# A change to a kernel

A Trainium2 kernel in raw Bass. Each change is traced through the code before it is run; then its result is given, and at the end why.

## The inputs

From the reference program:

~~~python
D_MODEL = 1024
BATCH = 1
SEQ = 1024
DEPTH = 2
RET_HEADS = 4
RET_DK = 128
RET_DV = 256
RET_CHUNK = 128
RET_THETA = 10000.0
DIL_HEADS = 8
DIL_HD = 64
DIL_PAIRS = ((128, 1), (512, 4), (2048, 16))
DIL_BLOCK = 128
ROPE_THETA = 500000.0
ROPE_DIMS = DIL_HD // 4
GDN_HEADS = 8
GDN_DK = 128
GDN_DV = 128
GDN_CHUNK = 64
GDN_CONV = 4
D_FF = 2816
FFN_CONV = 3
DN_ALPHA = (2.0 * DEPTH) ** 0.25
DN_BETA = (8.0 * DEPTH) ** -0.25
EPS = 1e-5
N_EVEN = (DEPTH + 1) // 2
N_ODD = DEPTH // 2
RET_QK_W = RET_HEADS * RET_DK
RET_V_W = RET_HEADS * RET_DV
DIL_W = DIL_HEADS * DIL_HD
EV_IN = 2 * RET_QK_W + 2 * RET_V_W + 3 * DIL_W
EV_MIX = RET_V_W + DIL_W
GDN_W = GDN_HEADS * GDN_DK
OD_IN = 4 * GDN_W + 2 * GDN_HEADS
kernel_name = "hybrid_retention_dilated_gdn_deepnorm"
F32 = jnp.float32
_drawn_inputs = setup_inputs
def setup_inputs(seed: int = 0) -> dict:
    key = jax.random.key(seed)
    ks = jax.random.split(key, 20)
    nrm = lambda kk, shape, scale: jax.random.normal(kk, shape, F32) * scale
    x = nrm(ks[0], (BATCH, SEQ, D_MODEL), 1.0)
    start = jax.random.randint(ks[1], (BATCH, 1), 0, 4096, dtype=jnp.int32)
    positions = start + jnp.arange(SEQ, dtype=jnp.int32)[None, :]
    ev_w_in = nrm(ks[2], (N_EVEN, D_MODEL, EV_IN), D_MODEL ** -0.5)
    ev_w_out = nrm(ks[3], (N_EVEN, EV_MIX, D_MODEL), EV_MIX ** -0.5 * DN_BETA)
    od_w_in = nrm(ks[4], (N_ODD, D_MODEL, OD_IN), D_MODEL ** -0.5)
    od_conv_w = nrm(ks[5], (N_ODD, GDN_CONV, 3 * GDN_W), GDN_CONV ** -0.5)
    od_a_log = jnp.log(jax.random.uniform(ks[6], (N_ODD, GDN_HEADS), F32, 1.0, 16.0))
    dt = jnp.exp(jax.random.uniform(ks[7], (N_ODD, GDN_HEADS), F32, math.log(1e-3), math.log(1e-1)))
    od_dt_bias = dt + jnp.log(-jnp.expm1(-dt))
    od_norm_w = 1.0 + nrm(ks[8], (N_ODD, GDN_DV), 0.02)
    od_w_out = nrm(ks[9], (N_ODD, GDN_W, D_MODEL), GDN_W ** -0.5 * DN_BETA)
    ffn_w_up = nrm(ks[10], (DEPTH, D_MODEL, 2 * D_FF), D_MODEL ** -0.5)
    ffn_conv_w = nrm(ks[11], (DEPTH, FFN_CONV, 2 * D_FF), FFN_CONV ** -0.5)
    ffn_conv_b = nrm(ks[12], (DEPTH, 2 * D_FF), 0.01)
    ffn_w_down = nrm(ks[13], (DEPTH, D_FF, D_MODEL), D_FF ** -0.5 * DN_BETA)
    ln1_g = 1.0 + nrm(ks[14], (DEPTH, D_MODEL), 0.02)
    ln1_b = nrm(ks[15], (DEPTH, D_MODEL), 0.01)
    ln2_g = 1.0 + nrm(ks[16], (DEPTH, D_MODEL), 0.02)
    ln2_b = nrm(ks[17], (DEPTH, D_MODEL), 0.01)
    return {"x": x, "positions": positions, "ev_w_in": ev_w_in, "ev_w_out": ev_w_out,
            "od_w_in": od_w_in, "od_conv_w": od_conv_w, "od_a_log": od_a_log,
            "od_dt_bias": od_dt_bias, "od_norm_w": od_norm_w, "od_w_out": od_w_out,
            "ffn_w_up": ffn_w_up, "ffn_conv_w": ffn_conv_w, "ffn_conv_b": ffn_conv_b,
            "ffn_w_down": ffn_w_down, "ln1_g": ln1_g, "ln1_b": ln1_b,
            "ln2_g": ln2_g, "ln2_b": ln2_b}
def setup_inputs(seed=0):
    import zlib
    import numpy as np
    out = dict(_drawn_inputs(seed))
    spreads = {}
    factors = {'od_norm_w': 24.525, 'ffn_conv_b': 8.0, 'ln1_b': 3.571, 'ln2_b': 3.768}
    for name, (base, spread) in spreads.items():
        noise = np.random.default_rng([zlib.crc32(name.encode()), seed]).standard_normal(out[name].shape)
        drawn = base * np.exp(spread * noise) if base else spread * noise
        out[name] = __import__('jax').numpy.asarray(drawn.astype(out[name].dtype))
    for name, factor in factors.items():
        out[name] = (out[name] * factor).astype(out[name].dtype)
    return out
~~~

## The kernel

This version passes the check below. Parts that the changes do not touch are left out, as marked.

~~~python
from contextlib import ExitStack
import numpy as np
import concourse.bass as bass
import concourse.mybir as mybir
from concourse.alu_op_type import AluOpType as ALU
P = 128
SEQ = 1024
D = 1024
TT = SEQ // P
KD = D // P
NB = 512
HALF_T = TT // 2
HALF = SEQ // 2
RET_HEADS, RET_DK, RET_DV = 4, 128, 256
# ... lines 15 to 23 left out
KF = D_FF // P
# ... lines 25 to 34 left out
class Scope:
# ... lines 36 to 38 left out
    def sbuf(self, name, shape, dt=F32, side=None):
        return self.ctx.enter_context(self.nc.sbuf_tensor(f"{self.prefix}_{name}", shape, dt, side=side))
    def psum(self, name, shape, dt=F32):
        return self.ctx.enter_context(self.nc.psum_tensor(f"{self.prefix}_{name}", shape, dt))
# ... lines 43 to 45 left out
    def clear(self):
        if self.sems:
            self.nc.clear_and_free_semaphores(self.sems)
# ... lines 49 to 54 stand in the diff
    def run(self, name, eng):
        if name in self.steps:
            self.steps[name](eng)
class Ahead:
    def __init__(self, sc, name, place, cuts, sources, n_in):
        self.place, self.sources = place, sources
        self.w_in = [sc.sem(f"{name}_w_in{s}") for s in range(n_in)]
        self.hi_ready = sc.sem(f"{name}_hi_ready")
# ... lines 63 to 69 left out
    def split_hi(self, act):
# ... lines 71 to 73 left out
        for cut in self.cuts:
            act.copy(hi[:, cut], raw[:, cut]).then_inc(self.hi_ready, 1)
    def split_lo(self, dve):
        hi, lo, raw = self.place
        for i, cut in enumerate(self.cuts):
            dve.wait_ge(self.hi_ready, i + 1)
            dve.tensor_tensor(lo[:, cut], raw[:, cut], f32(hi[:, cut]), ALU.subtract).then_inc(self.lo_ready, 1)
class AheadRows:
# ... lines 82 to 87 left out
    def split_hi(self, act):
        for s in range(2):
            act.wait_ge(self.a_in[s], 16)
            act.copy(self.hi[:, s], self.raw[:, s]).then_inc(self.weights.hi_ready, 1)
    def split_lo(self, dve):
        for s in range(2):
            dve.wait_ge(self.weights.hi_ready, s + 3)
# ... lines 95 to 100 left out
        self.rstd, self.power, self.ident, self.out, self.hi, self.raw = rstd, power, ident, out, hi, raw
        self.last = TT - 1
    def attach(self, sc, places):
        self.places = places
# ... lines 105 to 108 left out
        self.stored = sc.sem("late_stored")
# ... lines 110 to 157 left out
class FirstChunk:
    def __init__(self, nc, top, spare, below):
        W = RET_HEADS * RET_DK
# ... lines 161 to 168 left out
        self.factor = spare[:, 0:2 * RET_HEADS]
# ... lines 170 to 208 left out
        H = GDN_HEADS
# ... lines 210 to 220 left out
        H = GDN_HEADS
        sc.sbuf("first_chunk", [P, 10 * H * P + (LEVELS + 1) * BLK])
    def load_decay(self, sp, gc_rows):
        H = GDN_HEADS
# ... lines 225 to 233 left out
def project_tokens(nc, name, xhi, xlo, w, n_tiles, out, x_dram=None, beside=None, func=ACT.Copy,
                   stored=None, first=None, places=None):
    with ExitStack() as ctx:
        sc = Scope(nc, ctx, name)
        w_raw = sc.sbuf("w_raw", [P, KD, NB])
# ... lines 239 to 245 left out
        acc = sc.psum("acc", [P, 2, HALF_T, NB])
        w_in = first.w_in if first else [sc.sem(f"w_in{s}") for s in range(2)]
        hi_ready = first.hi_ready if first else sc.sem("hi_ready")
# ... lines 249 to 253 left out
        stored = stored or [sc.sem(f"stored{s}") for s in range(2)]
        KH = KD // 2
        if x_dram is not None:
            x_raw = sc.sbuf("x_raw", [P, KD, SEQ])
# ... lines 258 to 360 left out
        def _(pe):
            def products(n, first_tile):
                for h in range(2):
# ... lines 364 to 366 left out
                    for k in range(KD):
# ... lines 368 to 371 left out
                        for t in range(HALF_T):
# ... lines 373 to 375 left out
                            mm = pe.matmul(acc[:, h, t], xlo[:, k, tok], at(w_hi, k),
# ... lines 377 to 384 left out
                            other.run("pe_between", pe)
            pe.sem_inc(w_used, KD)
# ... lines 387 to 393 stand in the diff
    PLAIN = KD
    with ExitStack() as ctx:
        sc = Scope(nc, ctx, name)
# ... lines 397 to 399 left out
        with ExitStack() as shared:
            x_raw = Scope(nc, shared, name).sbuf("x_raw", [P, KD, SEQ])
# ... lines 402 to 404 left out
        acc = sc.psum("acc", [P, 2, HALF_T, NB])
# ... lines 406 to 410 left out
        hi_ready, lo_ready = sc.sem("hi_ready"), sc.sem("lo_ready")
# ... lines 412 to 415 left out
        added = sc.sem("added")
# ... lines 417 to 429 left out
        def banks(g, i):
            return acc[:, (g + i) % 2]
# ... lines 432 to 491 left out
        def _(pe):
# ... lines 493 to 504 left out
            def room(g, i, t):
# ... lines 506 to 509 left out
                if i == 0 and g > 0:
                    pe.wait_ge(added, 3 * HALF_T * (g - 1) + 2 * HALF_T + t + 1)
# ... lines 512 to 515 left out
                if i in (3, 5):
                    pe.wait_ge(added, 3 * HALF_T * g + (i // 2 - 1) * HALF_T + t + 1)
            def product(g, i):
# ... lines 519 to 522 left out
                for t in range(HALF_T):
                    room(g, i, t)
                    tok = slice(t * P, (t + 1) * P)
                    for k in range(KH):
# ... lines 527 to 529 left out
                        to, wh, wl = banks(g, i)[:, t], w_hi[:, p % 2, k], w_lo[:, p % 2, k]
                        pe.matmul(to, hi[:, tok], wh, start=(opens and k == 0), stop=False, skip_group_check=not opens)
# ... lines 532 to 543 stand in the diff
                act.wait_ge(x_in[h][k], 16)
                act.copy(xhi[:, k, toks[h]], x_raw[:, k, toks[h]]).then_inc(x_hi_ready, 1)
# ... lines 546 to 550 left out
            def split_hi(g, i):
# ... lines 552 to 562 left out
                for k in range(KH):
                    act.copy(w_hi[:, p % 2, k], source(i)[:, k]).then_inc(hi_ready, 1)
            def keep(g, i):
# ... lines 566 to 576 left out
                for t in range(HALF_T):
                    act.wait_ge(prod_done, HALF_T * p + t + 1)
                    act.copy((u2 if i == 2 else stage)[:, t], banks(g, i)[:, t]).then_inc(copied, 1)
            for k in range(KD):
                if k % KH == 0:
                    act.wait_ge(w_in[k // KH], 16)
                act.copy(w_hi[:, k // KH, k % KH], raw_left[:, k // KH, k % KH]).then_inc(hi_ready, 1)
# ... lines 584 to 611 left out
        def _(dve):
# ... lines 613 to 646 left out
            def add(g, i):
                p = ORDER * g + i
                for t in range(HALF_T):
                    if i == 1:
                        kept, made, side = stage, ORDER * g + 1, 1
                        dve.wait_ge(copied, 4 * HALF_T * g + t + 1)
                    elif i == 4:
                        kept, made, side = stage, ORDER * g + 3, 3
                        dve.wait_ge(copied, 4 * HALF_T * g + 2 * HALF_T + t + 1)
                    else:
                        kept, made, side = u2, ORDER * g + 5, 5
# ... lines 658 to 660 left out
            for k in range(KD):
                dve.wait_ge(hi_ready, k + 1)
# ... lines 663 to 698 left out
            dve.wait_ge(left_stored, 16 * GROUPS)
            chunk.rotate(dve)
        @block.gpsimd
        def _(pool):
# ... lines 703 to 709 stand in the diff
    LAST = KF - 1
    with ExitStack() as ctx:
        sc = Scope(nc, ctx, kept.prefix + "_tiles")
        c, conv, h = (x_raw[:, 2 * n:2 * n + 2] for n in range(3))
        sums = x_raw[:, 6:8].rearrange("p a (k n) -> p (a k) n", n=P).rearrange("p (i k) n -> p i k n", k=KH)
        taps = kept.sbuf("taps", [P, KF, 2, FFN_CONV + 1])
        kept.sbuf("align", [P, 16])
# ... lines 717 to 719 left out
        acc = sc.psum("acc", [P, 2, 2, SEQ])
# ... lines 721 to 731 left out
        hi_done, lo_done = sc.sem("hi_done"), sc.sem("lo_done")
        prod_done = sc.sem("prod_done")
        u1_done, u2_done, u3_done, u4_done = (sc.sem(f"u{n}_done") for n in range(1, 5))
        c11_done, c12_done, c21_done, c22_done = (kept.sem(f"c{e}_done") for e in (11, 12, 21, 22))
        tap_done = kept.sem("tap_done")
        tap_added = kept.sem("tap_added")
        gate_done = kept.sem("gate_done")
        up_done = kept.sem("up_done")
        h_done = kept.sem("h_done")
        SUMMED = (2, 1, 3)
        W = KF - PLAIN
# ... lines 743 to 758 left out
        def result(m, i):
            return bank[:, (ORDER * m + i) % 8]
# ... lines 761 to 824 left out
        def _(pe):
# ... lines 826 to 839 left out
            def product(m, i):
# ... lines 841 to 849 left out
                if i == 2 and m > 0:
                    pe.wait_ge(u2_done, m)
# ... lines 852 to 882 left out
            for g in range(2):
                for f in range(2):
                    pe.wait_ge(x_lo_done, 2 * f + 2)
                    for k in range(KD):
                        mm = pe.matmul(acc[:, 0, g, toks[f]], whole_hi[0][:, g, k], xlo[:, k, toks[f]], start=False,
                                       stop=(k == KD - 1))
                mm.then_inc(whole_done, 1)
            whole(1, [(g, 1, range(KH)) for g in range(2)]
                  + [(0, 0, range(KD)), (0, 1, range(KH, KD)), (1, 0, range(KD)), (1, 1, range(KH, KD))])
# ... lines 892 to 897 stand in the diff
                for g in range(2):
                    act.wait_ge(whole_done, 2 * j + g + 1)
# ... lines 900 to 906 left out
                    act.copy(c[:, g], acc[:, j, g]).then_inc(evicted, 1)
# ... lines 908 to 910 left out
            def first_difference_hi(k):
                act.wait_ge(t_summed, 4 * k + 4)
                act.copy(xhi[:, k, toks[1]], piece(0, k)).then_inc(t_hi_done, 1)
# ... lines 914 to 923 left out
            def keep_first(m):
# ... lines 925 to 927 left out
                act.copy(u1[:], result(m, 0)).then_inc(u1_done, 1)
# ... lines 929 to 931 left out
            act.copy(whole_hi[1], w_raw[:, 1]).then_inc(first_hi, 1)
# ... lines 933 to 1120 left out
def project_out(nc, name, a, k_tiles, w, resid, gain, bias, ident, out, hi=None, place=None,
                first=None, following=None, rows=None, a_stored=None, lead=None, raw=None, spread=False, more=None):
    with ExitStack() as ctx:
        sc = Scope(nc, ctx, name)
        w_raw = sc.sbuf("w_raw", [P, 2, D])
# ... lines 1126 to 1150 left out
        acc = sc.psum("acc", [P, HALF_T, 2, NB])
# ... lines 1152 to 1155 left out
        hi_ready = first.hi_ready if first else sc.sem("hi_ready")
# ... lines 1157 to 1172 left out
        stored = sc.sem("stored")
# ... lines 1174 to 1199 left out
        def beside(t):
# ... lines 1201 to 1264 left out
        def _(act):
            if lead:
                lead.run("scalar", act)
            if first and not rows:
                for s in range(2):
                    act.wait_ge(step_done, s + 1)
                    act.copy(a_hi[:, s], a_part(s, s, 0)).then_inc(hi_ready, 1)
            for hf in range(2):
                with act.Fori(1 if first and hf == 0 else 0, KP - hf * ENDING // 2) as i:
                    for s in range(2):
# ... lines 1275 to 1278 left out
                        act.copy(a_hi[:, s], a_part(2 * i + s, s, hf)).then_inc(hi_ready, 1)
                        act.wait_ge(w_in[s], 16 * (hf * KP + i) + 16)
                        act.copy(w_hi[:, s], w_raw[:, s]).then_inc(hi_ready, 1)
            for e in range(ENDING):
                if e in (0, 3):
                    act.wait_ge(step_done, 2 * k_tiles - ENDING + 1 + e // 2)
                a_from, w_from, a_landed, w_landed, count = raws(e)
                if a_landed:
                    act.wait_ge(a_landed, count)
                act.copy(parts(e)[0], a_from).then_inc(hi_ready, 1)
                act.wait_ge(w_landed, count)
                act.copy(parts(e)[2], w_from).then_inc(hi_ready, 1)
# ... lines 1291 to 1304 left out
                    act.copy(hi[:, :, t * P:(t + 1) * P], turned_ps(PLACE[t] if more else t))
                    act.copy(raw[:, :, t * P:(t + 1) * P], turned_ps(PLACE[t] if more else t)).then_inc(raw_copied, 1)
# ... lines 1307 to 1312 stand in the diff
                else:
                    pe.wait_ge(lo_ready, 2 * step + 6)
                for t in range(HALF_T):
# ... lines 1316 to 1318 left out
                    for aa, ww in ((a_hi, w_hi), (a_hi, w_lo), (a_lo, w_hi)):
                        for n in range(2):
                            mm = pe.matmul(acc[:, t, n], aa[:, s, tok], ww[:, s, n * NB:(n + 1) * NB],
# ... lines 1322 to 1489 left out
def project_heads(nc, name, a, w, resid, gain, bias, ident, out, hi, raw, place, first, following, held, a_held):
# ... lines 1491 to 1494 left out
    with ExitStack() as ctx:
        sc = Scope(nc, ctx, name)
        w_raw = sc.sbuf("w_raw", [P, 2, D])
# ... lines 1498 to 1509 left out
        acc = sc.psum("acc", [P, HALF_T, 2, NB])
# ... lines 1511 to 1525 left out
        stored = sc.sem("stored")
# ... lines 1527 to 1540 left out
        def _(sp):
# ... lines 1542 to 1558 left out
            for t in range(OWN - 1):
                sp.wait_ge(finished, t + 1)
                sp.dma_start(out[t * P:(t + 1) * P, :], y[:, t]).then_inc(stored, 16)
            sp.wait_ge(stored, 16 * (OWN - 1))
        @block.scalar
        def _(act):
# ... lines 1565 to 1570 left out
            def split_w(step):
                i = step - 2
                act.wait_ge(w_in[i % 2], 16 * (i // 2 + 1))
                act.copy(weights(step)[0], w_raw[:, i % 2]).then_inc(w_hi_done, 1)
            def hold_a(e):
                act.copy(a_held_hi[:, e], a[:, ENDING + e, HALF:SEQ]).then_inc(held_hi_done, 1)
            for step in range(STEPS):
# ... lines 1578 to 1583 left out
                if step == 6:
                    following.split_hi(act)
            for t in range(EARLY):
                act.wait_ge(turned, t + 1)
                act.copy(hi[:, :, t * P:(t + 1) * P], turned_ps(t))
# ... lines 1589 to 1594 stand in the diff
                    pe.wait_ge(first.lo_ready, step + 1)
                else:
# ... lines 1597 to 1711 left out
ROT = ROT_A + ROT_B
# ... lines 1713 to 1721 left out
def rotary_tables(sc, positions, inv_freq, cos, sin):
# ... lines 1723 to 1734 left out
    count = [0]
# ... lines 1736 to 1793 left out
def retention(nc, hp, hp_stored, mask_dram, chunk_decay, ident, cos, sin, a, dil_q, dil_k, chunk):
    H, W = RET_HEADS, RET_HEADS * RET_DK
# ... lines 1796 to 1799 left out
    with ExitStack() as ctx:
        sc = Scope(nc, ctx, "ret")
        chunk.place(sc)
        qk, prod, vg, scaled, factor = chunk.qk, chunk.prod, chunk.vg, chunk.scaled, chunk.factor
# ... lines 1804 to 1818 left out
        t_ps = bank[:, 0:3].rearrange("p b n -> p (b n)").rearrange("p (h t) -> p h t", t=P)
# ... lines 1820 to 1825 left out
        dq_turned, dq_copied = sc.sem("dq_turned"), sc.sem("dq_copied")
# ... lines 1827 to 1840 left out
        y_done = sc.sem("y_done")
        y_turned = sc.sem("y_turned")
        y_copied = sc.sem("y_copied")
# ... lines 1844 to 1956 left out
        def _(pe):
# ... lines 1958 to 1961 left out
            def output(n):
                pe.wait_ge(y_done, 8 + 4 * n + 4)
                for c in range(2 * H):
# ... lines 1965 to 1970 stand in the diff
                for h in range(2 * H):
                    pe.transpose(t_ps[:, h], rot[s][:, h], ident[:])
                pe.wait_ge(scaled_done, 2 + n + 1)
                for h in range(H):
                    mm = pe.transpose(t_ps[:, 2 * H + h], scaled[:, h], ident[:])
# ... lines 1976 to 1983 left out
                pe.wait_ge(masked, 1 + n)
                pe.wait_ge(dk_copied, n)
# ... lines 1986 to 1991 stand in the diff
                mm.then_inc(dq_turned, 1)
                if prev:
                    output(n - 1)
                pe.wait_ge(masked, 1 + n + 1)
                for c in range(NBH // 4):
                    mm = pe.transpose(s_ps[:, c], small[:, s, (NBH // 4 + c) * P:(NBH // 4 + c + 1) * P], ident[:])
                mm.then_inc(dk_turned, 1)
                pe.wait_ge(y_done, 8 + 4 * n)
                for h in range(H):
                    v = vg[:, s, h * RET_DV:(h + 1) * RET_DV]
                    pe.matmul(o_ps[:, h], feat[:, 2 * H + h], state[:, s, h], start=True, stop=False)
# ... lines 2003 to 2009 stand in the diff
            act.sem_inc(y_copied, 2)
            act.sem_inc(gate_ready, 1)
            for part in range(3):
                act.wait_ge(hp_stored[part], hp_stores[part])
            def output(n):
                act.wait_ge(y_turned, 1 + n + 1)
                act.copy(a[:, 0:2 * H, ds(n * P, P)], t_ps[:, 0:2 * H]).then_inc(y_copied, 1)
            def body(n, s, prev, one, two):
                act.wait_ge(vg_in[s], 8 * (n - s) + 16)
                act.wait_ge(y_done, 4 * n + 4)
# ... lines 2020 to 2022 left out
                act.copy(feat[:], t_ps).then_inc(feat_ready, 1)
                act.wait_ge(dq_turned, n + 1)
                act.mul(dil_q[:, :, ds(n * P, P)], t_ps[:, 2 * H:3 * H], DIL_HD ** -0.5).then_inc(dq_copied, 1)
# ... lines 2026 to 2029 left out
                if two:
                    act.wait_ge(cos_done, 2 * n + 2)
                    act.wait_ge(sin_done, 2 * n + 2)
                    act.dma_start(qk[:, s], hp[ds((n + 2) * P, P), 0:2 * W]).then_inc(qk_in[s], 16)
# ... lines 2034 to 2065 left out
def dilated(nc, hp, masks, ident, parts, q_t, k_t, a):
    V0 = RET_IN + 2 * DIL_W
    H, K0 = DIL_HEADS, RET_HEADS * RET_DV // P
# ... lines 2069 to 2071 left out
    with ExitStack() as ctx:
        sc = Scope(nc, ctx, "dil")
# ... lines 2074 to 2091 left out
        pt_ps = bank[:, 6:8].rearrange("p b (h t) -> p (b h) t", t=P)
        y_ps = [bank[:, (t + 2) % 8].rearrange("p (c t) -> p c t", t=P) for t in range(TT)]
        v_in = [sc.sem(f"v_in{s}") for s in range(4)]
        stored = [sc.sem(f"stored{s}") for s in range(2)]
# ... lines 2096 to 2117 left out
        y_done = sc.sem("y_done")
        y_turned = sc.sem("y_turned")
        y_copied = sc.sem("y_copied")
# ... lines 2121 to 2144 left out
        def _(sp):
# ... lines 2146 to 2152 left out
            def gather(place, c, t0, t1):
                for s in range(2):
                    sp.wait_ge(stored[s], 16 * (place + 1) * (TT // 2))
# ... lines 2156 to 2178 left out
        def _(pe):
# ... lines 2180 to 2193 left out
            def turn_probs(u, high):
                for h in range(H // 2):
                    for b in range(0 if has_before(u) else 1, 2):
# ... lines 2197 to 2203 stand in the diff
                if u > 0:
                    pe.wait_ge(high_copied, u)
# ... lines 2206 to 2220 left out
                        pe.matmul(o_ps[:, h], probs_t[:, 2 * h], v_window(u - 1, h), start=True, stop=False)
                    mm = pe.matmul(o_ps[:, h], probs_t[:, 2 * h + 1], v_window(u, h), start=not has_before(u), stop=True)
# ... lines 2223 to 2235 stand in the diff
                for h in range(H // 2 * high, H // 2 * (high + 1)):
                    if h % 4 == 0:
# ... lines 2238 to 2240 left out
            def copy_probs(u, high):
                act.wait_ge(pt_high if high else pt_low, u + 1)
                half = slice(H, 2 * H) if high else slice(0, H)
                act.copy(own(probs_t[:, half], has_before(u)), own(pt_ps, has_before(u))
# ... lines 2245 to 2259 left out
            for t in range(0, TT, 2):
                act.wait_ge(y_turned, t + 1)
                act.copy(a[:, K0:K0 + KC, t * P:(t + 1) * P], y_ps[t]).then_inc(y_copied, 1)
# ... lines 2263 to 2350 left out
def conv_tokens(nc, name, xhi, xlo, x_raw, w_raw, w, taps_dram, ident, n_tiles, feat, out, sumsq, first, places, following, stored, late):
    QK, Q = 2 * GDN_HEADS, GDN_HEADS
    KH = KD // 2
    PLAIN = 2
    ORDER = 7
    BANKS = 6
    PAIRS = n_tiles // 2
    W = PAIRS - PLAIN
    LAST = PAIRS - 1
    SUMMED = (2, 1, 3)
    with ExitStack() as ctx:
        sc = Scope(nc, ctx, name)
        c, conv, rows = (x_raw[:, 2 * n:2 * n + 2] for n in range(3))
        rows = rows.rearrange("p s (t n) -> p s t n", n=P)
# ... lines 2365 to 2384 left out
        hi_done, lo_done = sc.sem("hi_done"), sc.sem("lo_done")
        prod_done = sc.sem("prod_done")
        u1_done, u2_done, u3_done, u4_done = (sc.sem(f"u{n}_done") for n in range(1, 5))
        c11_done, c12_done, c21_done, c22_done = (sc.sem(f"c{e}_done") for e in (11, 12, 21, 22))
# ... lines 2389 to 2414 left out
        def result(m, i):
            return bank[:, (ORDER * m + i + 2) % BANKS]
# ... lines 2417 to 2422 left out
        def _(sp):
            def load_raw(j):
                sp.dma_start(w_raw[:, j % 2], w[2 * j:2 * j + 2].rearrange("g p k n -> p g k n")).then_inc(raw_in[j % 2], 16)
# ... lines 2426 to 2430 left out
            sp.dma_start(taps[:], taps_dram).then_inc(taps_in, 16)
# ... lines 2432 to 2438 left out
            for m in range(W):
                for j in range(2 * m + 2, 2 * m + 4):
                    store_feat(j)
                if m + 2 < W:
                    sp.wait_ge(lo_done, ORDER * (m + 1))
                    load_raw(m + 4)
            sp.wait_ge(lo_done, ORDER * W)
            sp.wait_ge(prod_done, ORDER * (W - 1) + 3)
            following.load(sp)
# ... lines 2448 to 2450 left out
        def _(pe):
            def whole_part(j, g, f, ks, opening, last):
                for k in ks:
                    for ww, xx in ((whole_hi, xhi), (whole_hi, xlo), (whole_lo, xhi)):
                        mm = pe.matmul(whole(j, g, f), ww[j][:, g, k], xx[:, k, toks[f]],
                                       start=(opening and k == ks[0] and ww is whole_hi and xx is xhi),
# ... lines 2457 to 2465 stand in the diff
                    pe.wait_ge(u4_done, m)
                if m > 0 and i == 2:
# ... lines 2468 to 2473 left out
                if m > 0 and i == 5:
                    pe.wait_ge(c21_done, m)
# ... lines 2476 to 2527 left out
            for m in range(W):
                for i in range(ORDER):
# ... lines 2530 to 2532 left out
                    if i == 3:
# ... lines 2534 to 2541 stand in the diff
                act.wait_ge(whole_done, 2 * j + g + 1)
# ... lines 2543 to 2551 left out
            def first_difference_hi(k):
                act.wait_ge(t_summed, 4 * k + 4)
                act.copy(xhi[:, k, toks[1]], piece(0, k)).then_inc(t_hi_done, 1)
# ... lines 2555 to 2564 left out
            def keep_first(m):
# ... lines 2566 to 2568 left out
                act.copy(u1[:], result(m, 0)).then_inc(u1_done, 1)
            def last_tap(j, g):
# ... lines 2571 to 2576 left out
                else:
                    act.wait_ge(c22_done, j - PLAIN + 1)
                    act.wait_ge(c21_done, j - PLAIN + 1)
# ... lines 2580 to 2659 left out
        def _(dve):
# ... lines 2661 to 2763 left out
            for m in range(W):
# ... lines 2765 to 2787 left out
                else:
                    following.split_lo(dve)
# ... lines 2790 to 2794 left out
        if late:
            @block.gpsimd
            def _(pool):
# ... lines 2798 to 2804 stand in the diff
        sc = Scope(nc, ctx, name)
        b11, b21 = (sc.sbuf(f"raw{n}", [P, KH, NB]) for n in (11, 21))
        kept = sc.sbuf("kept", [P, HALF_T, NB])
# ... lines 2808 to 2811 left out
        acc = sc.psum("acc", [P, 2, HALF_T, NB])
        w_in = {n: sc.sem(f"w_in{n}") for n in (11, 21, 12, 22)}
        hi_ready, lo_ready = sc.sem("hi_ready"), sc.sem("lo_ready")
# ... lines 2815 to 2817 left out
        added = sc.sem("added")
# ... lines 2819 to 2831 left out
        def banks(p):
            return acc[:, (0, 1, 0, 1, 0, 1, 0)[p]]
# ... lines 2834 to 2837 left out
        def _(sp):
# ... lines 2839 to 2841 left out
            for i, (h, n, place) in enumerate(((0, 0, stage), (1, 1, stage), (0, 1, kept), (1, 0, stage))):
                sp.wait_ge(gated, HALF_T * (i + 1))
                sp.dma_start(rows(h, n), place[:]).then_inc(stored[h], 16)
                if i == 0:
                    sp.wait_ge(prod_done, HALF_T * 3)
                    sp.wait_ge(hi_ready, KH * 3)
# ... lines 2848 to 2858 left out
        def _(pe):
            def room(p, t):
                if p in (2, 4, 6):
                    pe.wait_ge(copied, (p // 2 - 1) * HALF_T + t + 1)
                if p in (3, 5):
                    pe.wait_ge(added, (p // 2 - 1) * HALF_T + t + 1)
            def product(p, t):
# ... lines 2866 to 2868 left out
                for k in range(KH):
                    if t == 0:
                        if p == 0:
                            pe.wait_ge(first.lo_ready, k + 1)
# ... lines 2873 to 2875 left out
                    to, wh, wl = banks(p)[:, t], w_hi[p % 2][:, k], w_lo[p % 2][:, k]
                    pe.matmul(to, hi[:, tok], wh, start=(opens and k == 0), stop=False, skip_group_check=not opens)
                    pe.matmul(to, hi[:, tok], wl, start=False, stop=False, skip_group_check=not opens)
                    mm = pe.matmul(to, lo[:, tok], wh, start=False, stop=(k == KH - 1), skip_group_check=not opens)
                mm.then_inc(prod_done, 1)
            for p in range(ORDER):
                for t in range(HALF_T):
                    product(p, t)
                    if p == 0 and t == 1:
                        other.run("pe_early", pe)
                    if p == 0 and t == 2:
# ... lines 2887 to 2892 stand in the diff
                if p >= 2:
                    act.wait_ge(prod_done, HALF_T * (p - 1))
                if p in (1, 5):
                    act.wait_ge(w_in[21 if p == 1 else 22], 16)
                for k in range(KH):
                    if p in (2, 3, 4, 6):
                        act.wait_ge(w_summed, {3: 1, 2: 2, 4: 3, 6: 4}[p])
                    act.copy(w_hi[p % 2][:, k], source(p)[:, k]).then_inc(hi_ready, 1)
            def keep(p, tiles):
# ... lines 2902 to 2904 left out
                if p == 4:
                    act.wait_ge(stored[0], 32)
                for t in tiles:
                    act.wait_ge(prod_done, HALF_T * p + t + 1)
                    act.copy((kept if p == 2 else stage)[:, t], banks(p)[:, t]).then_inc(copied, 1)
            def silu(i):
                place = kept if i == 2 else stage
                if i == 3:
                    act.wait_ge(stored[1], 32)
                for t in range(HALF_T):
                    if i < 3:
                        act.wait_ge(added, HALF_T * i + t + 1)
                        act.activation(place[:, t], place[:, t], ACT.Silu).then_inc(gated, 1)
                    else:
                        act.wait_ge(prod_done, HALF_T * 6 + t + 1)
                        act.activation(place[:, t], banks(6)[:, t], ACT.Silu).then_inc(gated, 1)
            for h in range(2):
                act.sem_inc(stored[h], 16)
# ... lines 2923 to 2978 left out
def project_decay(sc, lent, xhi, xlo, w_dram, a_log, dt_bias, upper, ident, gates, sumsq, gc_rows):
    H = GDN_HEADS
    beta, g, gc, exp_rest, exp_all, c, cc, k_len, q_eps = gates
    w_raw = sc.sbuf("w_raw", [P, KD, 2 * H])
# ... lines 2983 to 2988 left out
    rows = sc.sbuf("rows", [4 * H, SEQ])
# ... lines 2990 to 2994 left out
    acc = sc.sbuf("acc", [P, TT, 2 * H])
# ... lines 2996 to 3070 left out
    count = [0]
# ... lines 3072 to 3133 left out
    first = -((r // 2 == j // 2) & (r < j)).astype(np.float32)
# ... lines 3135 to 3140 left out
def delta_rule(nc, feat, kv, gc_rows, gate_dram, norm_w, upper, ident, gates, gate_stored, kv_stored, a, following, chunk):
    H = GDN_HEADS
# ... lines 3143 to 3147 left out
    with ExitStack() as ctx:
        sc = Scope(nc, ctx, "gdn")
        chunk.place(sc)
        x, x_t, gc_row, first, joins = chunk.x, chunk.x_t, chunk.gc_row, chunk.first, chunk.joins
# ... lines 3152 to 3181 left out
        fours = [bank[:, i].rearrange("p (h t) -> p h t", t=P) for i in range(8)]
        halves = bank[:].rearrange("p b (e h t) -> p b e h t", h=HG, t=BLK)
        t_ps, d_ps, e_ps, first_ps = ([halves[:, b + q, e] for q in range(2)] for b, e in ((0, 0), (2, 0), (2, 1), (2, 1)))
# ... lines 3185 to 3205 left out
        o_done, y_copied = sc.sem("o_done"), sc.sem("y_copied")
        o_squared, o_summed, o_norm_step = sc.sem("o_squared"), sc.sem("o_summed"), sc.sem("o_norm_step")
        weighted, gated_done, y_done = sc.sem("weighted"), sc.sem("gated_done"), sc.sem("y_done")
# ... lines 3209 to 3258 left out
        def _(pe):
# ... lines 3260 to 3332 left out
            def outputs(n, q):
# ... lines 3334 to 3339 left out
                else:
                    pe.wait_ge(y_copied, 2 * (n - 1) + q + 1)
# ... lines 3342 to 3353 left out
            def turn_out(n):
                pe.wait_ge(y_done, H * (n + 1))
# ... lines 3356 to 3361 left out
                for h in range(H):
                    mm = pe.transpose(c_both[:, h], gated[:, h], ident[:])
                mm.then_inc(y_turned, 1)
            def key_values(n, q):
                pe.wait_ge(k_d_done, H * (n + 1))
                pe.wait_ge(v_copied, 2 * n + q + 1)
                pe.wait_ge(attn_done, 2 * (n + 1) + q + 1)
# ... lines 3369 to 3378 stand in the diff
            for n in range(TT):
                more = n + 1 < TT
# ... lines 3381 to 3411 left out
                if more:
                    for q in range(2):
# ... lines 3414 to 3420 stand in the diff
                s = m % 2
                act.wait_ge(gc_in[s], 16 * (m // 2) + 16)
# ... lines 3423 to 3429 left out
            def copy_y(n):
                for q in range(2):
# ... lines 3432 to 3435 left out
                    act.copy(group(y, q), d4_ps[q]).then_inc(y_copied, 1)
                act.wait_ge(y_copied, 2 * n + 2)
# ... lines 3438 to 3455 left out
            def finish_outputs(n):
                act.wait_ge(gated_done, n + 1)
                act.wait_ge(o_norm_step, 2 * n + 2)
                for h in range(H):
                    act.activation(gated[:, h], gated[:, h], ACT.Copy, scale=o_norm[:, h:h + 1]).then_inc(y_done, 1)
# ... lines 3461 to 3678 left out
def build(nc, t, out):
# ... lines 3680 to 3692 left out
        sc = Scope(nc, ctx, name)
# ... lines 3694 to 3703 left out
        sc = Scope(nc, ctx, name)
# ... lines 3705 to 3712 left out
        sc = Scope(nc, ctx, name)
# ... lines 3714 to 3717 left out
    def up_weights(ctx, name):
        with ExitStack() as shared:
            w_raw = Scope(nc, shared, name).sbuf("w_raw", [P, 2, 2, KD, P])
        with ExitStack() as shared:
            a_held = [Scope(nc, shared, name).sbuf(f"a_{part}_held", [P, KD // 2, HALF], F32R) for part in ("hi", "lo")]
        sc = Scope(nc, ctx, name)
# ... lines 3724 to 3729 left out
    with ExitStack() as top_ctx:
# ... lines 3731 to 3737 left out
        hp_stored = [top.sem(f"hp_stored{s}") for s in range(3)]
        h_stored = [[top.sem(f"h{layer}_stored{s}") for s in range(2)] for layer in range(2)]
        ident = top.sbuf("ident", [P, P])
        upper = top.sbuf("upper", [P, P])
        load_constants(nc, [(ident, t["ident"]), (upper, t["upper"])])
# ... lines 3743 to 3745 left out
        with ExitStack() as inner:
            tables = Scope(nc, inner, "even_rot")
            cos = tables.sbuf("cos", [P, TT, ROT], side="right")
            sin = tables.sbuf("sin", [P, TT, ROT], side="right")
            with ExitStack() as even_x_ctx:
# ... lines 3751 to 3757 stand in the diff
            w_raw, split, _ = up_weights(ctx, "ffn0")
            turned_ctx = ctx.enter_context(ExitStack())
# ... lines 3760 to 3762 left out
            retention(nc, hp, hp_stored, t["ret_mask"], chunk_decay, ident, cos, sin, mixed, dil_q, dil_k, chunk)
        dilated(nc, hp, t["dil_masks"], ident, parts, dil_q, dil_k, mixed)
        turned_ctx.close()
        one, two = weight_place(places_ctx, "one"), weight_place(places_ctx, "two")
        up_first = first_up(top, "ffn0_up", t["ffn_up0"], two)
        hi, lo, more = split_operand(x_ctx, "ffn0_x", True)
        late = project_out(nc, "even_out", mixed, EV_MIX // P, k_rows(t["ev_w_out"]), t["x"],
                           t["ln1_g"][0:1], t["ln1_b"][0:1], ident, x1, hi, place=one, following=up_first,
                           raw=mixed[:, 0:KD], more=more)
        down_first = first_rows(top, "ffn0_down", t["ffn_down0"], two)
# ... lines 3773 to 3779 stand in the diff
            qkv_first = Ahead(top, "odd_qkv", one, 2, [t["od_w_qkv"][j].rearrange("p k n -> p (k n)") for j in range(2)], 2)
            gate_first = Ahead(top, "odd_gate", one, KD // 2,
                               [t["od_w_gate"][0, :, 0:KD // 2].rearrange("p k n -> p (k n)")], 2)
            late = project_out(nc, "ffn0_down", None, KF, k_rows(t["ffn_down0"]), x1, t["ln2_g"][0:1], t["ln2_b"][0:1],
                               ident, x2, x2_hi, place=two, first=down_first, following=qkv_first,
                               rows=rows, a_stored=h_stored[0], lead=rest, raw=mixed[:, 0:KD], more=more)
            differences = conv_tokens(nc, "odd_qkv", x2_hi, x2_lo, mixed[:, 0:KD], w_raw, t["od_w_qkv"], t["od_taps"], ident, 3 * GDN_W // P,
                        feat, kv, sumsq, qkv_first, (one, two), gate_first, kv_stored, late)
            ctx.close()
            chunk = DeltaFirst(nc, top)
            project_gate(nc, "odd_gate", x2_hi, x2_lo, differences, t["od_w_gate"], gate,
# ... lines 3791 to 3797 stand in the diff
        mixed = Scope(nc, top_ctx, "odd").sbuf("mixed", [P, KD, SEQ])
        delta_rule(nc, feat, kv, gc_rows, gate, t["od_norm_w"], upper, ident,
                   gates, gate_stored, kv_stored, mixed, out_first, chunk)
        w_raw, split, a_held = up_weights(top_ctx, "ffn1")
        two = weight_place(top_ctx, "four")
        up_first = first_up(top, "ffn1_up", t["ffn_up1"], two)
        x_ctx = top_ctx.enter_context(ExitStack())
        hi, lo, held = held_operand(x_ctx, "ffn1_x")
        late = project_heads(nc, "odd_out", mixed, k_rows(t["od_w_out"]), x2, t["ln1_g"][1:2], t["ln1_b"][1:2],
                             ident, x3, hi, mixed, one, out_first, up_first, held, a_held)
        down_first = first_rows(top, "ffn1_down", t["ffn_down1"], two)
# ... lines 3809 to 3815 stand in the diff
def load_constants(nc, pairs):
    with ExitStack() as ctx:
# ... lines 3818 to 3855 left out
def kernel(**inputs):
# ... lines 3857 to 3865 left out
    result = run_bass_kernel_spmd(nc, [feeds], core_ids=[0])
    return result.results[0]["out_y"].reshape(1, SEQ, D)
~~~

## The check

Each version is built for the chip and then run in the instruction-level simulator with its race detector on. The run must end, and the outputs must be finite and agree with the reference within bounds. A version can fail by a data race, a semaphore race, a deadlock, NaN or inf, wrong values, a read of memory that it has not written, or a refusal by the build. The simulator fills memory that was never written with NaN and refuses most reads of bytes that still belong to an earlier tile.

## Change 1, to the kernel above

~~~diff
--- before.py
+++ after.py
@@ -49,6 +49,9 @@
             self.nc.all_engine_barrier()
 def f32(ap):
     return ap.bitcast(F32)
+def keep_busy(pe, to, ident, count):
+    for _ in range(count):
+        pe.matmul(to, ident[:], ident[:], start=True, stop=True)
 class Beside:
     def __init__(self, **steps):
         self.steps = steps
@@ -387,7 +390,7 @@
             products(0, True)
             with pe.Fori(1, n_tiles) as n:
                 products(n, False)
-def project_pairs(nc, name, xhi, xlo, w, n_tiles, out, x_dram, beside, stored, chunk, factor, cos, sin):
+def project_pairs(nc, name, xhi, xlo, w, n_tiles, out, x_dram, beside, stored, chunk, factor, cos, sin, ident):
     KH = KD // 2
     ORDER = 7
     GROUPS = (n_tiles - 1) // 2
@@ -532,12 +535,17 @@
                         pe.matmul(to, hi[:, tok], wl, start=False, stop=False, skip_group_check=not opens)
                         mm = pe.matmul(to, lo[:, tok], wh, start=False, stop=(k == KH - 1), skip_group_check=not opens)
                     mm.then_inc(prod_done, 1)
+            keep_busy(pe, acc[:, 1, 3, 0:P], ident, 40)
+            pe.wait_ge(hi_ready, 1)
+            keep_busy(pe, acc[:, 1, 3, 0:P], ident, 8)
             for h in range(2):
                 for k in range(KD):
                     plain(h, k)
             for g in range(GROUPS):
                 for i in range(ORDER):
                     product(g, i)
+            pe.wait_ge(added, 3 * HALF_T * GROUPS)
+            keep_busy(pe, banks(GROUPS - 1, ORDER - 2)[:, 3, 0:P], ident, 11)
         @block.scalar
         def _(act):
             def split_x(h, k):
@@ -703,7 +711,7 @@
             pool.wait_ge(lo_ready, PLAIN + KH * (ORDER * GROUPS - 1))
             chunk.sines(pool, sin)
             chunk.scale(pool)
-def ffn_up(nc, kept, xhi, xlo, x_raw, w_raw, w, taps_dram, h_dram, h_stored, first, places, following, rows, late=None):
+def ffn_up(nc, kept, xhi, xlo, x_raw, w_raw, w, taps_dram, h_dram, h_stored, first, places, following, rows, ident, late=None):
     KH = KD // 2
     PLAIN = 2
     ORDER = 7
@@ -892,6 +900,8 @@
             for m in range(W):
                 for i in range(ORDER):
                     product(m, i)
+            pe.wait_ge(c21_done, W - 1)
+            keep_busy(pe, result(W, 0)[:, 0:P], ident, 12)
         @block.scalar
         def _(act):
             def evict(j):
@@ -1307,6 +1317,10 @@
         @block.tensor
         def _(pe):
             pe.sem_inc(step_done, 2)
+            if not first:
+                keep_busy(pe, acc[:, HALF_T - 1, 1, 0:P], ident, 48)
+                pe.wait_ge(hi_ready, 2)
+                keep_busy(pe, acc[:, HALF_T - 1, 1, 0:P], ident, 8)
             def products(step, s, hf, opening, last):
                 if first and opening and hf == 0:
                     pe.wait_ge(lo_ready, 7)
@@ -1589,6 +1603,7 @@
                 act.copy(raw[:, :, t * P:(t + 1) * P], turned_ps(t)).then_inc(raw_copied, 1)
         @block.tensor
         def _(pe):
+            keep_busy(pe, acc[:, HALF_T - 1, 1, 0:P], ident, 8)
             def operands_ready(step):
                 pe.wait_ge(a_lo_done, step + 1)
                 if step < 2:
@@ -1965,6 +1980,8 @@
                     mm = pe.transpose(t_ps[:, c], y[:, c // 2, (c % 2) * P:(c % 2 + 1) * P], ident[:])
                 mm.then_inc(y_turned, 1)
             def body(n, s, prev, one, two):
+                if not prev:
+                    keep_busy(pe, t_ps[:, 0], ident, 4)
                 pe.wait_ge(rot_done, 2 + 2 * n + 2)
                 pe.wait_ge(y_copied, n + 1)
                 pe.wait_ge(dq_copied, n)
@@ -1986,6 +2003,8 @@
                 for h in range(H):
                     mm = pe.matmul(s_ps[:, h], feat[:, H + h], feat[:, h], start=True, stop=True)
                 mm.then_inc(scores_done, 1)
+                if not prev:
+                    keep_busy(pe, t_ps[:, 2 * H], ident, 14)
                 pe.wait_ge(qk_rot, 2 + 2 * n + 2)
                 for c in range(NBH // 4):
                     mm = pe.transpose(t_ps[:, 2 * H + c], small[:, s, c * P:(c + 1) * P], ident[:])
@@ -2003,7 +2022,10 @@
                     mm = pe.matmul(o_ps[:, h], scores[:, h], v, start=False, stop=True)
                 mm.then_inc(o_done, 1)
             by_chunks(pe, body)
+            pe.wait_ge(dq_copied, TT)
+            keep_busy(pe, t_ps[:, 2 * H], ident, 38)
             output(TT - 1)
+            keep_busy(pe, t_ps[:, 2 * H], ident, 8)
         @block.scalar
         def _(act):
             act.sem_inc(squared, 4)
@@ -2197,7 +2219,9 @@
                         mm = pe.transpose(pt_ps[:, 2 * h + b], probs[:, u % 2, high * (H // 2) + h, b * P:(b + 1) * P],
                                           ident[:])
                 mm.then_inc(pt_high if high else pt_low, 1)
+            keep_busy(pe, pt_ps[:, 0], ident, 16)
             score(0)
+            keep_busy(pe, pt_ps[:, 0], ident, 16)
             score(1)
             for u in range(UNITS):
                 pe.wait_ge(exp_done, 8 * u + 4)
@@ -2223,13 +2247,17 @@
                 mm.then_inc(o_done, 1)
             pe.wait_ge(maxed, 8 * UNITS)
             for t in range(TT):
-                pe.wait_ge(y_done, t + 1)
                 if t == TT - 2:
                     pe.wait_ge(o_copied, 2 * UNITS)
+                if t >= TT - 2:
+                    keep_busy(pe, y_ps[TT - 1][:, 0], ident, 36)
+                pe.wait_ge(y_done, t + 1)
                 flat = y[:, t].rearrange("p h e -> p (h e)")
                 for c in range(KC):
                     mm = pe.transpose(y_ps[t][:, c], flat[:, c * P:(c + 1) * P], ident[:])
                 mm.then_inc(y_turned, 1)
+            pe.wait_ge(y_copied, 1)
+            keep_busy(pe, y_ps[0][:, 0], ident, 6)
         @block.scalar
         def _(act):
             def exps(u, high):
@@ -2457,9 +2485,13 @@
                                        stop=(last and k == ks[-1] and ww is whole_lo))
                 return mm
             def product(m, i):
-                pe.wait_ge(lo_done, ORDER * m + i + 1)
+                if m > 0 or i > 0:
+                    pe.wait_ge(lo_done, ORDER * m + i + 1)
                 if m == 0 and i < 6:
                     pe.wait_ge(evicted, (2, 2, 3, 3, 4, 4)[i])
+                if m == 0 and i == 0:
+                    keep_busy(pe, result(0, 0)[:, 0:P], ident, 22)
+                    pe.wait_ge(lo_done, 1)
                 if m > 0 and i == 0:
                     pe.wait_ge(u2_done, m)
                 if m > 0 and i == 1:
@@ -2534,8 +2566,11 @@
                         turn_tile(2 * m + 2)
                     if i == 6:
                         turn_tile(2 * m + 3)
+            pe.wait_ge(u2_done, W)
             for g in range(2):
+                keep_busy(pe, result(W, 0)[:, 0:P], ident, (40, 20)[g])
                 turn_tile(2 * LAST + g)
+            keep_busy(pe, result(W, 0)[:, 0:P], ident, 10)
         @block.scalar
         def _(act):
             def evict(j, g):
@@ -2798,7 +2833,7 @@
                 late.root(pool)
         return t_hi, t_lo
 def project_gate(nc, name, xhi, xlo, differences, w, out, beside, stored, first, places, over, kv_stored, chunk, feat, kv, gc_rows,
-                 delta_consts):
+                 delta_consts, ident):
     KH = KD // 2
     ORDER = 7
     with ExitStack() as ctx:
@@ -2887,6 +2922,8 @@
                         other.run("pe_between", pe)
                     if p == 1 and t == 1:
                         other.run("pe_halfway", pe)
+            pe.wait_ge(added, 3 * HALF_T)
+            keep_busy(pe, acc[:, 1, 3, 0:P], ident, 10)
         @block.scalar
         def _(act):
             def split_hi(p):
@@ -3369,10 +3406,12 @@
                 for h in in_group(q):
                     mm = pe.matmul(d4_ps[q][:, h % HG], k_d[:, n % 2, h], v_new[:, h], start=True, stop=True)
                 mm.then_inc(kv_done, 1)
+            keep_busy(pe, fours[0][:, 0], ident, 10)
             for q in range(2):
                 kk(0, q)
             for q in range(2):
                 qk(0, q)
+            keep_busy(pe, fours[0][:, 0], ident, 22)
             first_x(0)
             for q in range(2):
                 products_b(0, 1, q)
@@ -3414,7 +3453,9 @@
                         products_b(n + 1, 1, q)
             for q in range(2):
                 outputs(TT - 1, q)
+            keep_busy(pe, fours[0][:, 0], ident, 60)
             turn_out(TT - 1)
+            keep_busy(pe, fours[0][:, 0], ident, 8)
         @block.scalar
         def _(act):
             def decays(m):
@@ -3751,7 +3792,7 @@
                 chunk = FirstChunk(nc, top, spare, 20 * SEQ)
                 x_hi, x_lo = split_operand(even_x_ctx, "even_x")
                 project_pairs(nc, "even_in", x_hi, x_lo, t["ev_w_in"], EV_IN // NB, hp, t["x_turned"],
-                              lambda sc: rotary_tables(sc, t["positions"], t["inv_freq"], cos, sin), hp_stored, chunk, t["ret_factor"], cos, sin)
+                              lambda sc: rotary_tables(sc, t["positions"], t["inv_freq"], cos, sin), hp_stored, chunk, t["ret_factor"], cos, sin, ident)
             with ExitStack() as shared:
                 mixed = Scope(nc, shared, "even").sbuf("mixed", [P, EV_MIX // P, SEQ])
             Scope(nc, ctx, "even").sbuf("x_raw", [P, KD, SEQ])
@@ -3773,7 +3814,7 @@
         rows = AheadRows(top, "ffn0_down", *split, hidden, down_first)
         up = Scope(nc, ctx, "ffn0_up")
         rest = ffn_up(nc, up, hi, lo, mixed[:, 0:KD], w_raw, t["ffn_up0"], t["ffn_taps0"], hidden, h_stored[0], up_first,
-                      (two, one), down_first, rows, late)
+                      (two, one), down_first, rows, ident, late)
         x_ctx.close()
         with ExitStack() as x2_ctx:
             x2_hi, x2_lo, more = split_operand(x2_ctx, "odd_x", True)
@@ -3791,7 +3832,7 @@
                          lambda sc, lent: project_decay(sc, lent, x2_hi, x2_lo, t["od_w_ba"], t["od_a_log"],
                                                         t["od_dt_bias"], upper, ident, gates, sumsq, gc_rows),
                          gate_stored, gate_first, (one, two), 12 * SEQ + KF * 2 * (FFN_CONV + 1) + 16, kv_stored, chunk, feat, kv, gc_rows,
-                         (t["delta_first"], t["delta_joins"]))
+                         (t["delta_first"], t["delta_joins"]), ident)
         places_ctx.close()
         one = weight_place(top_ctx, "three")
         out_first = first_rows(top, "odd_out", t["od_w_out"], one)
@@ -3809,7 +3850,7 @@
         rows = AheadRows(top, "ffn1_down", *split, hidden, down_first)
         up = Scope(nc, top_ctx, "ffn1_up")
         rest = ffn_up(nc, up, hi, lo, mixed, w_raw, t["ffn_up1"], t["ffn_taps1"], hidden, h_stored[1], up_first,
-                      (two, one), down_first, rows, late)
+                      (two, one), down_first, rows, ident, late)
         x_ctx.close()
         project_out(nc, "ffn1_down", None, KF, k_rows(t["ffn_down1"]), x3, t["ln2_g"][1:2], t["ln2_b"][1:2],
                     ident, out, place=two, first=down_first, rows=rows, a_stored=h_stored[1], lead=rest, spread=True)
~~~

### Trace

1. The hunks, in diff order.
- `keep_busy` is new: `count` PE matmuls, `ident` as both operands, output `to`, start and stop set, no semaphore.
- `project_pairs`: `ident` parameter; 40 + 8 matmuls into `acc[:, 1, 3, 0:P]` around `wait_ge(hi_ready, 1)`; at the end a wait on `added` and 11 matmuls.
- `ffn_up`: `ident`; at the end a wait on `c21_done`, 12 matmuls into `result(W, 0)`.
- `project_out`: without `first`, 48 + 8 into `acc[:, 3, 1]` around `hi_ready` 2.
- `project_heads`: 8 into the same bank.
- `retention`: `t_ps[:, 0]` and `t_ps[:, 2 * H]` in the first chunk; `t_ps[:, 2 * H]` after a `dq_copied` wait and again after the last output.
- `dilated`: `pt_ps[:, 0]` around `score(0)`; `o_copied` wait moved ahead of `y_done`; `y_ps[TT - 1]`; then `y_ps[0]` after `y_copied` 1.
- `conv_tokens`: first `lo_done` wait moved; `result(0, 0)`; tail into `result(W, 0)`.
- `project_gate`: tail after `added` 12.
- `delta_rule`: `fours[0][:, 0]` at four places.
- Callers pass `ident`.

2. Operands. `ident = top.sbuf("ident", [P, P])` is filled by `load_constants` before any of these functions. Both operands are 128 x 128 from SBUF and the output is 128 fp32 columns in one bank. Every destination is a 128-column PSUM slice. The arguments line up: `rows, ident, late` in both `ffn_up` calls, `sin, ident` in `project_pairs`, and a trailing `ident` in `project_gate`. Legal.

3. Stale accumulation: can a dummy result leak into a real sum? The Trainium skill's PSUM page says a first matmul with the clear flag resets the bits of the bank and overwrites. The product lines use `start=(opens and k == 0)`, and transposes overwrite. Each leading dummy goes into a bank whose real group has not opened. PE matmuls complete in program order by the TensorE page, so the order on PE itself holds.

4. `project_pairs` start. Bank 7 (`acc[:, 1, 3]`) has no reader before a product has finished. `hi_ready` is raised by ACT's first weight copy, which waits `w_in`, not PE. No cycle.

5. `project_pairs` end. `EV_IN` is 4608, so 9 tiles and GROUPS = 4; the wait is 48. The adds run over i = 1, 4 and a third case, 4 tiles each, so 12 per group and 48 in all. `banks(3, 5)` is half (3+5)%2 = 0. Half 0 holds products 1, 3, 5 of g = 3, exactly those read by the three adds (`made` = +1, +3, +5). Product 6 and the ACT copies are in half 1. After 48 the bank has no reader, and all products the adds need are issued beforehand.

6. `ffn_up` end. KF = 22, W = 20, so `result(20, 0)` is bank 140 % 8 = 4. Its last user is index 132 = 7*18 + 6, m = 18. In `conv_tokens`, i = 5 waits `c21_done` m for index 7m - 1, product 6 of m - 1, so c21 is the reader of product 6. `c21_done` 19 covers m = 0..18. Indices 133..139 fill banks 5,6,7,0,1,2,3. Closed, provided the unseen c21 line has the same role here.

7. `project_out` and `project_heads`. Only `even_out` lacks `first`, so `hi_ready` is local. ACT's first two increments are the `a_hi` and `w_hi` copies of step 0, needing loads and the initial `step_done`, which PE raises before the dummies. Bank 7 is opened later by its own products. `project_heads` has only the dummies before its first product. No reader exists yet in either.

8. `retention`, first chunk. `t_ps` is banks 0..2; index 0 is bank 0, index 8 bank 2. The first dummies precede every transpose. The second set follows the scores matmul, which reads `feat`; `act.copy(feat[:], t_ps)` made that, so bank 2 has been read. The code itself next writes `t_ps[:, 2 * H + c]` there with only the `qk_rot` wait between, a wait on SBUF data.

9. `retention`, end. `dq_copied` rises once per chunk, 8 = TT at the end; `act.mul` is the last reader of `t_ps[:, 8:12]`. `output(7)` writes indices 0..7, banks 0 and 1, and ACT copies `t_ps[:, 0:2 * H]`, the same two. The dummies stay in bank 2, so no collision.

10. `dilated`, start and loop. `pt_ps` is banks 6 and 7, first filled by `turn_probs(0)`, after both scores. `y_ps[7]` is bank (7+2)%8 = 1, `y_ps[6]` bank 0. At t = 6 PE waits `o_copied` in full, then writes bank 1; at t = 7 the dummies precede that tile's transposes on the same queue. Swapping the `y_done` and `o_copied` waits: both come from work on products already issued, so no cycle.

11. `dilated`, tail. `y_ps[0]` is bank 2, read by ACT's t = 0 copy, whose `then_inc(y_copied, 1)` is ACT's first. Question: can another engine raise `y_copied` first? ACT takes only even t; the odd copies are in omitted lines. If they raise the same semaphore, value 1 may come from tile 1 while ACT still reads bank 2. The printed lines show ACT alone raising it. This remains open rather than proved.

12. `conv_tokens` start. `result(0, 0)` is bank 2, released by `evicted` 2 as before; only the `lo_done` 1 wait comes later, still before the product's first read of split weights. For m > 0 or i > 0 the wait is unchanged.

13. `conv_tokens` end. 24 tiles, PAIRS 12, W = 10. `result(10, 0)` is bank 72 % 6 = 0; the last user is 7*9+1+2 = 66, product 1 of m = 9. The rule `if m > 0 and i == 0: wait_ge(u2_done, m)` frees exactly that index, and the tail waits `u2_done` 10. Products stay within banks 0..5 by BANKS = 6. Closed.

14. `project_gate` end. Half 1 held p = 1, 3, 5; `added` 12 covers the three sets of four that `silu` waits for. p = 6 is in half 0, read by ACT. Closed.

15. `delta_rule`. Bank 0 holds `t_ps[0]`. The first dummies precede all writes. After `qk(0, q)` bank 0 must not hold a kk or qk result; their placement is in omitted lines. Seen lines put `t_ps` in banks 0 and 1, `d_ps`, `e_ps`, `first_ps` in 2 and 3. At the end, the inverse work in bank 0 has been consumed before `outputs(7, q)`. The dummies after `turn_out` need `c_both` off bank 0, also unseen. No printed line shows a clash.

16. Weighing. Every tail whose bank can be computed is released by a matching wait, and no cycle appears. The riskiest access is the write to `y_ps[0]` in `dilated`, closed by `wait_ge(y_copied, 1)` if ACT is its only source; next the `fours[0]` writes. If either were wrong, a race would come first. The forecast is a pass.

Verdict before the run: it passes the check (chance of passing: 70 in 100).

### Result

The version failed with a semaphore race.

~~~text
SemaphoreRace: PE (I-5529) waits for semaphore $152 dil_y_copied >= 1, which can be met by Activation (I-5890) (incremented it to 1) and also by DVE (I-6603) (incremented it to 5), DVE (I-6605) (incremented it to 6), DVE (I-6607) (incremented it to 7): on hardware the wait may pass after either.
~~~

## Trying a fix

Step 11 left this open: PE's `wait_ge(y_copied, 1)` may pass on one of DVE's increments (reported as 5, 6, 7) instead of Activation's `y_ps[0]` copy (reported as 1). Four even tiles plus, likely, DVE's four odd ones make TT increments; a wait for TT counts every one.

~~~diff
--- before.py
+++ after.py
@@ -2257,5 +2257,5 @@
                     mm = pe.transpose(y_ps[t][:, c], flat[:, c * P:(c + 1) * P], ident[:])
                 mm.then_inc(y_turned, 1)
-            pe.wait_ge(y_copied, 1)
+            pe.wait_ge(y_copied, TT)
             keep_busy(pe, y_ps[0][:, 0], ident, 6)
         @block.scalar
~~~

With all eight copies counted, no order of Activation and DVE lets the wait pass early, and bank 2 has been read before the six matmuls overwrite it. PE has by then issued every transpose, so no cycle is visible. The risk is the unseen DVE loop: fewer than four increments would deadlock. A later fault, most likely around the `fours[0]` matmuls in `delta_rule`, may also have been hidden. A pass is likelier. Chance of passing: 80 in 100.

The patched version passed the check.

The run bears out that `y_copied` reaches TT and no second fault showed; the patched version was not run on a chip. The four DVE increments were a guess at left-out lines. The patch cures the fault and keeps all six matmuls, but they no longer overlap any `y_copied` copy, though only tile 0's bank matters. Putting them before the last tile's transposes, on `y_ps[TT - 1]`, would need no such wait, since the `o_copied` wait already covers that bank, but they would then no longer follow the last transposes; this was not run.

## Why change 1 failed

For a wait for at least a count, an uncounted increment is safe if it is ordered after the wait or after the counted increments. The reported DVE increments are ordered after neither PE's wait nor Activation's first copy. In the printed lines before the change, PE wrote no `y_ps` bank after its transposes, so it needed no such wait.

By the Trainium skill's PSUM page, a PE write and a ScalarE read on one bank and quadrant at once collide and give wrong data. PE reaches the wait only after issuing all eight tiles' transposes, so that timing is possible rather than likely (not run).

The trace in hindsight. Step 11 was the place. It asked the right question about `pe.wait_ge(y_copied, 1)` and left the point "open rather than proved"; step 16 then called the write closed "if ACT is its only source". The message shows that condition to be false, and step 16's sentence that every tail whose bank can be computed is released by a matching wait was false for this tail. The printed loop `for t in range(0, TT, 2)` gives ACT four of eight tiles, while PE turns all eight in `for t in range(TT)`; that gap was reason enough to lower the chance. Step 11 also framed the danger only as a data race; the check objects to the ambiguous wait itself, without needing the overlap to occur.

The arithmetic of steps 5, 6 and 13 recounts correctly: 48 adds, bank 4 for `result(20, 0)`, bank 0 for `result(10, 0)`. The places in `delta_rule` that step 15 left open stand unchanged in the patched version.

To carry over. When a change adds a wait for at least a count, or an increment to a semaphore with such a wait, list every increment on every engine. Then ask whether each one that the wait does not count is ordered after the wait or after the increments that it counts. A producer loop that covers only every second tile leaves the other tiles to lines that have to be found, because they may raise the same semaphore.
